# A change to a kernel

A Trainium2 kernel in Tile for eight cores. Each change is traced through the code before it is run; then its result is given, and at the end why.

## The inputs

From the reference program:

~~~python
D_MODEL = 1024
BATCH = 1
SEQ = 512
DEPTH = 1
PLE_DIM = 256
CONV_CH = 512
CONV_WIDTH = 31
ATTN_HEADS = 4
ATTN_HD = 64
ATTN_VD = 2 * ATTN_HD
ATTN_QK = ATTN_HEADS * 2 * ATTN_HD
ATTN_W = ATTN_HEADS * ATTN_VD
POOL_CH = 512
POOL_WINDOWS = (2, 4, 8, 16)
POOL_GROUPS = 4
POOL_GC = POOL_CH // POOL_GROUPS
N_BRANCH = 3
D_FF = 4 * D_MODEL
REL_BUCKETS = 32
REL_MAX_DIST = 128
Q_BLOCK = 128
EPS = 1e-6
IN_SPLITS = (CONV_CH, CONV_CH, ATTN_QK, ATTN_QK, ATTN_W, POOL_CH, N_BRANCH * D_MODEL)
D_IN = CONV_CH * 2 + ATTN_QK * 2 + ATTN_W + POOL_CH + N_BRANCH * D_MODEL
kernel_name = "hybrid_gated_conv_diffattn_pool_block"
_drawn_inputs = setup_float32
def setup_float32(seed: int = 0) -> dict:
    key = jax.random.key(0)
    ks = jax.random.split(key, 32)
    f32 = jnp.float32
    def nrm(k, shape, fan_in):
        return jax.random.normal(k, shape, f32) * (fan_in ** -0.5)
    def gain(k, shape):
        return 1.0 + 0.05 * jax.random.normal(k, shape, f32)
    def small(k, shape):
        return 0.02 * jax.random.normal(k, shape, f32)
    L = DEPTH
    return {
        "x": jax.random.normal(ks[0], (BATCH, SEQ, D_MODEL), f32),
        "p": jax.random.normal(ks[1], (DEPTH, BATCH, SEQ, PLE_DIM), f32),
        "rel_bias": 0.5 * jax.random.normal(ks[2], (REL_BUCKETS, ATTN_HEADS), f32),
        "g_pre_mix": gain(ks[3], (L, D_MODEL)),
        "w_in": nrm(ks[4], (L, D_MODEL, D_IN), D_MODEL),
        "conv_dw_w": nrm(ks[5], (L, CONV_WIDTH, 1, CONV_CH), CONV_WIDTH),
        "conv_dw_b": small(ks[6], (L, CONV_CH)),
        "conv_ln_g": gain(ks[7], (L, CONV_CH)),
        "conv_ln_b": small(ks[8], (L, CONV_CH)),
        "w_conv_out": nrm(ks[9], (L, CONV_CH, D_MODEL), CONV_CH),
        "lam_p": 0.1 * jax.random.normal(ks[10], (L, 4, ATTN_HD), f32),
        "subln_g": gain(ks[11], (L, ATTN_VD)),
        "w_attn_out": nrm(ks[12], (L, ATTN_W, D_MODEL), ATTN_W),
        "pool_w": nrm(ks[13], (L, POOL_GROUPS, POOL_GC, POOL_GC), POOL_GC),
        "pool_scale": gain(ks[14], (L, POOL_CH)),
        "w_pool_out": nrm(ks[15], (L, POOL_CH, D_MODEL), POOL_CH),
        "w_out": nrm(ks[16], (L, D_MODEL, D_MODEL), D_MODEL),
        "g_post_mix": gain(ks[17], (L, D_MODEL)),
        "g_pre_mlp": gain(ks[18], (L, D_MODEL)),
        "w_mlp_in": nrm(ks[19], (L, D_MODEL, D_FF), D_MODEL),
        "w_mlp_out": nrm(ks[20], (L, D_FF, D_MODEL), D_FF),
        "g_post_mlp": gain(ks[21], (L, D_MODEL)),
        "w_ple_proj": nrm(ks[22], (L, PLE_DIM, D_MODEL), PLE_DIM),
        "w_ple_gate": nrm(ks[23], (L, D_MODEL, D_MODEL), D_MODEL),
    }
def setup_float32(seed=0):
    import zlib
    import numpy as np
    out = dict(_drawn_inputs(seed))
    spreads = {}
    factors = {'conv_dw_b': 3.995, 'conv_ln_g': 2.897, 'conv_ln_b': 8.0}
    for name, (base, spread) in spreads.items():
        noise = np.random.default_rng([zlib.crc32(name.encode()), seed]).standard_normal(out[name].shape)
        drawn = base * np.exp(spread * noise) if base else spread * noise
        out[name] = __import__('jax').numpy.asarray(drawn.astype(out[name].dtype))
    for name, factor in factors.items():
        out[name] = (out[name] * factor).astype(out[name].dtype)
    return out
def setup_inputs():
    return {k: jnp.asarray(v).astype(jnp.bfloat16) for k, v in setup_float32(0).items()}
~~~

## The kernel

This version passes the check below. Parts that the changes do not touch are left out, as marked.

~~~python
import ml_dtypes
import numpy as np
import concourse.tile as tile
from concourse import bass, mybir
BF = mybir.dt.bfloat16
F = mybir.dt.float32
A = mybir.AluOpType
AF = mybir.ActivationFunctionType
AX = mybir.AxisListType
S = 512
D = 1024
EPS = 1e-6
ALL = ("core_a", "core_b", "hbm")
OFF_CA, OFF_CB, OFF_Q, OFF_K, OFF_V, OFF_PU, OFF_GL = 0, 512, 1024, 1536, 2048, 2560, 3072
def input_shard_spec():
    return {
        "x": (None, ALL, None),
        "p": (None, None, ALL, None),
        "rel_bias": (None, ("core_a", "core_b")),
        "pool_scale": (None, ("core_a", "core_b")),
        "conv_dw_w": (None, None, None, ALL),
        "conv_dw_b": (None, ALL),
        "w_mlp_in": (None, None, ALL),
        "w_mlp_out": (None, ALL, None),
    }
def _bucket(n):
    if n < 16:
        return n
    v = np.float32(np.log(np.float32(n) / np.float32(16))) / np.float32(np.log(128 / 16)) * np.float32(16)
    return min(16 + int(v), 31)
# ... lines 31 to 64 left out
def kernel(tc, ins, outs):
    nc = tc.nc
    V, SC, PE, GP, SY = nc.vector, nc.scalar, nc.tensor, nc.gpsimd, nc.sync
# ... lines 68 to 70 left out
    a_dr = nc.inline_tensor(a_np, name="csta")
    c_dr = nc.inline_tensor(c_np, name="cstb")
    bands_dr = nc.inline_tensor(bands_np, name="bands")
    hank = nc.dram_tensor("hankel", [1, 384], BF, kind="Internal")
    sync_dep = mybir.DependencyInfo(mybir.DependencyClass.Sync, mybir.DependencyReason.DATA)
    with tc.sbuf_pool(name="sb", bufs=1) as sb, tc.psum_pool(name="ps", bufs=8) as ps:
        def bank(nm, dt=F):
            return ps.tile([128, 512 if dt == F else 1024], dt, name=nm, tag="bk")
        def T(nm, shape, dt=BF, **kw):
            return sb.tile(shape, dt, name=nm, **kw)
        def tmp(nm):
            return sb.tile([128, 512], F, name=nm, tag="tmp", bufs=3)
        h_src = [T(f"hs{i}", [128, 128]) for i in range(4)]
        h_all = [T(f"ha{i}", [128, 8, 128]) for i in range(4)]
        g_src, g_all = [T(f"gs{i}", [128, 8, 64]) for i in range(3)], T("g_all", [128, 8, 192])
# ... lines 86 to 91 left out
        f_all = [T(f"fa{i}", [128, 8, 128 if i < 3 else 64]) for i in range(5)]
        y_src = [T(f"ys{i}", [128, 256]) for i in range(2)]
        y_all = [T(f"ya{i}", [128, 8, 256]) for i in range(2)]
        recv = [*h_all, g_all, u_all, p_all, o_all, *x1_all, *f_all, *y_all]
        with tc.collective(replica_groups=groups, shared_outs=[r[:] for r in recv], sems=len(recv) + 3) as cc, tc.manual_schedule():
            sems = list(cc.sems)
            def a2a(dst, src):
                sem = sems.pop()
                inc = cc.remote_dma_broadcast_einops(dst[:], src, remote_sem=sem, rearrange="R p S f -> S p R f")
                cc.wait_inc(sem, inc, acquire=[dst[:]])
            def gather(dst, src):
                sem = sems.pop()
                inc = cc.remote_dma_broadcast_einops(dst[:], src, remote_sem=sem, repeat="R p f -> S p R f")
                cc.wait_inc(sem, inc, acquire=[dst[:]])
            def memset(nm, shape, v, dt=BF):
                t = T(nm, shape, dt)
                V.memset(t[:], v)
                return t
            b3 = lambda ap, k: ap.rearrange("p (k t) -> p k t", k=k)
            bc = lambda ap, k: ap.unsqueeze(1).to_broadcast([128, k, 64])
            bt = lambda ap, k: ap.unsqueeze(2).to_broadcast([128, k, 64])
            xo, gpre, csa = T("xo", [128, 512]), T("gpre", [128, 512]), T("csa", [128, 640])
            SY.dma_start(out=xo[:], in_=ins["x"][0].rearrange("t (h c) -> (t h) c", h=2))
            SC.dma_start(out=gpre[:], in_=bass.AP(ins["g_pre_mix"], 0, [[0, 64], [512, 2], [1, 512]]))
            SC.dma_start(out=csa[:], in_=a_dr[:, :])
            pid = SY.partition_id()
            ident, e2, oh = csa[:, 0:128], csa[:, 128:256], csa[0:33, 256:640]
            eh = memset("eh", [128, 2], -0.5, F)
            first = T("first", [128, 1], F)
            SC.activation(first[:], eh[:, 0:1], AF.Exp)
            up = memset("up", [128, 544], 0.0)
            rel = memset("rel", [33, 1], 1.0)
            taps = memset("taps", [16, 128], 0.0)
            rows = memset("rows", [64, 128], 0.0)
            GP.dma_start(out=rel[0:32, :], in_=ins["rel_bias"][:, :])
            GP.dma_start(out=taps[0:16, 0:64], in_=ins["conv_dw_w"][0, 0:31:2, 0, :])
            GP.dma_start(out=taps[0:15, 64:128], in_=ins["conv_dw_w"][0, 1:31:2, 0, :])
            w_in = ins["w_in"][0].rearrange("(k p) f -> p k f", p=128)
            w_in6 = w_in[:, :, 0:3072].rearrange("p k (c f) -> p k c f", c=6)
            wqk, wc = T("wqk", [128, 8, 2, 64]), T("wc", [128, 8, 2, 64])
# ... lines 132 to 134 left out
            for i in range(2):
                SY.dma_start(out=wqk[:, :, i, :], in_=w_in6[:, :, 2 + i, bass.ds(pid * 64, 64)])
            for i in range(2):
                SY.dma_start(out=wc[:, :, i, :], in_=w_in6[:, :, i, bass.ds(pid * 64, 64)])
            SY.dma_start(out=cst[:], in_=c_dr[:, :])
            SY.dma_start(out=wvp[:, :, 128:192], in_=w_in6[:, :, 5, bass.ds(pid * 64, 64)])
            warm = bank("warm")
            def heat(n):
                for _ in range(n):
                    PE.matmul(warm[:], lhsT=up[:, 0:128], rhs=up[:, 0:512], start=True, stop=True)
            heat(6)
            npow = [0]
            def power(o, i, n, scale=None, after=None):
                npow[0] += 1
                rows_ = o.shape[0]
                v = T(f"pw{npow[0]}", [128, n], F)
                if scale is None:
                    V.tensor_scalar(v[0:rows_, :], i, EPS, None, op0=A.add)
                else:
                    V.tensor_scalar(v[0:rows_, :], i, scale, EPS, op0=A.mult, op1=A.add)
                GP.tensor_tensor(o, v[0:rows_, :], eh[0:rows_, 0:n], op=A.pow)
                if after is not None:
                    V.tensor_scalar(o, o, after, None, op0=A.mult)
            xsq, msh = T("xsq", [128, 512]), T("msh", [128, 1], F)
            SC.activation(xsq[:], xo[:], AF.Square, scale=1.0 / 32, accum_out=msh[:])
            xg = T("xg", [128, 512])
            V.tensor_tensor(xg[:], xo[:], gpre[:], op=A.mult)
            pairf = T("pairf", [128, 128], F)
            V.tensor_copy(pairf[:], e2)
            ms_ps = bank("ms_ps")
            PE.matmul(ms_ps[:, 0:1], lhsT=pairf[:], rhs=msh[:], start=True, stop=True)
            rsx = T("rsx", [128, 1], F)
            power(rsx[:], ms_ps[:, 0:1], 1)
            b_ps = bank("b_ps")
            PE.matmul(b_ps[0:1, 0:384], lhsT=rel[:], rhs=oh, start=True, stop=True)
            b_row = T("b_row", [1, 384])
            SC.copy(b_row[:], b_ps[0:1, 0:384])
            SY.dma_start(out=hank[:, :], in_=b_row[:])
            dgx = T("dgx", [128, 128])
            V.tensor_scalar(dgx[:], ident, rsx[:], None, op0=A.mult)
            heat(2)
            ht_ps = bank("ht_ps")
            for c in range(4):
                PE.matmul(ht_ps[:, c * 128:(c + 1) * 128], lhsT=xg[:, c * 128:(c + 1) * 128], rhs=dgx[:], start=True, stop=True)
            for c in range(4):
                src = ht_ps[:, c * 128:(c + 1) * 128].rearrange("p (t h) -> p h t", h=2)
                dst = h_src[c][:].rearrange("p (h t) -> p h t", h=2)
                if c % 2:
                    SC.copy(dst, src)
                else:
                    V.tensor_copy(dst, src)
# ... lines 186 to 207 left out
            def held(ins_, n=3):
                if len(flight) >= n:
                    tc.add_manual_dep(ins_.ins, flight[-n].ins.name, sync_dep, reason="keep the DMA queue short")
                flight.append(ins_)
            def load_w(nm, src, kt, n, step):
                w = T(nm, [128, kt, n])
                v = src.rearrange("(k p) f -> p k f", p=128)
                for i in range(0, kt, step):
                    held(SY.dma_start(out=w[:, i:i + step, :], in_=v[:, i:i + step, :]))
                return w
            v_gl = w_in[:, :, bass.ds(pid * 384 + OFF_GL, 384)]
            for i in range(0, 8, 2):
                held(SY.dma_start(out=wgl[:, i:i + 2, :], in_=v_gl[:, i:i + 2, :]))
            pw = T("pw", [64, 128])
            held(SY.dma_start(out=pw[:], in_=ins["pool_w"][0].rearrange("g c d -> (g c) d")[bass.ds(pid * 64, 64), :]))
            wpo = load_w("wpo", ins["w_pool_out"][0], 4, D, 1)
            wco = load_w("wco", ins["w_conv_out"][0], 4, D, 1)
            wao = load_w("wao", ins["w_attn_out"][0], 4, D, 1)
            wo = T("wo", [128, 8, D])
            wo_v = ins["w_out"][0].rearrange("(k p) f -> p k f", p=128)
            for i in range(4):
                for kk in (0, 4):
                    held(SY.dma_start(out=wo[:, kk:kk + 4, i * 256:(i + 1) * 256], in_=wo_v[:, kk:kk + 4, i * 256:(i + 1) * 256]))
            held(SY.dma_start(out=p_own[:], in_=ins["p"][0, 0]))
            w1 = load_w("w1", ins["w_mlp_in"][0], 8, 512, 2)
            w2, wpp, wpg = T("w2", [128, 4, D]), T("wpp", [128, 2, D]), T("wpg", [128, 8, D])
            wpg_v = ins["w_ple_gate"][0].rearrange("(k p) f -> p k f", p=128)
            def load_gate(r):
                for k in r:
                    held(SY.dma_start(out=wpg[:, k, :], in_=wpg_v[:, k, :]))
            def load_rest(after):
                w2_v = ins["w_mlp_out"][0].rearrange("(k p) f -> p k f", p=128)
                for k in range(4):
                    ld = SY.dma_start(out=w2[:, k, :], in_=w2_v[:, k, :])
                    if k == 0:
                        tc.add_manual_dep(ld.ins, after.ins.name, sync_dep, reason="exchanges first")
                    held(ld)
                wpp_v = ins["w_ple_proj"][0].rearrange("(k p) f -> p k f", p=128)
                for k in range(2):
                    held(SY.dma_start(out=wpp[:, k, :], in_=wpp_v[:, k, :]))
                load_gate(range(8))
            qT, kT = memset("qT", [128, S], 0.0), memset("kT", [128, S], 0.0)
            neg512, ones1 = memset("neg512", [128, 128], -1.0 / 512), memset("ones1", [128, 128], 1.0)
            onesh = memset("onesh", [64, 128], 0.5)
            c512, c128 = memset("c512", [128, 1], 1.0 / 512), memset("c128", [128, 1], 1.0 / 128)
            c4096, c1024 = memset("c4096", [128, 1], 1.0 / 4096), memset("c1024", [128, 1], 1.0 / 1024)
            tp_ps = bank("tp_ps", BF)
            PE.transpose(tp_ps[:, 0:16], taps[:], ident[0:16, 0:16])
            wt = T("wt", [128, 16], F)
            V.tensor_copy(wt[:], tp_ps[:, 0:16])
            dg = T("dg", [128, 16, 64])
            V.tensor_tensor(dg[:], e2h.unsqueeze(1).to_broadcast([128, 16, 64]),
                            wt[:].unsqueeze(2).to_broadcast([128, 16, 64]), op=A.mult)
            xT_ps = bank("xT_ps", BF)
            for c in range(4):
                PE.transpose(xT_ps[:, c * 128:(c + 1) * 128], xo[:, c * 128:(c + 1) * 128], ident)
            xT = T("xT", [128, 512])
            V.tensor_copy(xT[:].rearrange("p (h c t) -> p c h t", h=2, c=4), xT_ps[:, 0:512].rearrange("p (c t h) -> p c h t", h=2, c=4))
            heat(4)
            def block(t, w, m0, m1, r):
                for i in r:
                    PE.matmul(t[:], lhsT=w[:, korder[i], m0:m1], rhs=h_of(korder[i]), start=i == 0, stop=i == 7)
            wqk_f, wc_f = wqk[:].rearrange("p k c f -> p k (c f)"), wc[:].rearrange("p k c f -> p k (c f)")
            qk, cab = bank("qk"), bank("cab")
            block(qk, wqk_f, 0, 128, range(8))
            SC.activation(qT[0:64, :], qk[0:64, :], AF.Copy, scale=0.125)
            V.tensor_copy(kT[0:64, :], qk[64:128, :])
            block(cab, wc_f, 0, 128, range(8))
            nm, pr, sm, rc, dgi, s_ps = {}, {}, {}, {}, {}, {}
            def scores(i):
                n = (i + 1) * 128
                s_ps[i] = s = bank("s_ps")
                PE.matmul(s[:, 0:n], lhsT=qT[:, i * 128:(i + 1) * 128], rhs=kT[:, 0:n], start=True, stop=False)
                if i:
                    PE.matmul(s[:, n - 256:n], lhsT=anti, rhs=hsb[:], start=False, stop=True)
                else:
                    PE.matmul(s[:, 0:128], lhsT=anti, rhs=hsb[:, 128:256], start=False, stop=True)
            def rowmax(i):
                n = (i + 1) * 128
                nm[i] = T(f"nm{i}", [128, 1], F)
                V.tensor_reduce(nm[i][:], s_ps[i][:, 0:n], axis=AX.X, op=A.max, negate=True)
            def expo(i):
                n = (i + 1) * 128
                pr[i], sm[i] = T(f"pr{i}", [128, n]), T(f"sm{i}", [128, 1], F)
                SC.activation(pr[i][:], s_ps[i][:, 0:n], AF.Exp, bias=nm[i][:], accum_out=sm[i][:])
            def recip(i):
                rc[i], dgi[i] = T(f"rc{i}", [128, 1], F), T(f"dg{i}", [128, 128])
                V.reciprocal(rc[i][:], sm[i][:])
                V.tensor_scalar(dgi[i][:], ident, rc[i][:], None, op0=A.mult)
# ... lines 297 to 310 left out
            def vp_mm(t):
                vps[t] = bank("vp_ps")
                for i, k in enumerate(korder):
                    for hh in range(2):
                        PE.matmul(vps[t][hh * 64:hh * 64 + 64, 0:192], lhsT=h_of(k)[:, 2 * t + hh, :], rhs=wvp[:, k, :], start=i == 0, stop=i == 7)
# ... lines 316 to 341 left out
            def p_mm(i):
                pts[i] = bank("pt_ps")
                for j in range(i + 1):
                    PE.matmul(pts[i][:, j * 128:(j + 1) * 128], lhsT=pr[i][:, j * 128:(j + 1) * 128], rhs=dgi[i][:], start=True, stop=True)
            def p_ev(i):
                n = (i + 1) * 128
                pt[i] = T(f"pt{i}", [128, n])
                if i % 2:
                    SC.copy(pt[i][:], pts[i][:, 0:n])
                else:
                    V.tensor_copy(pt[i][:], pts[i][:, 0:n])
            o_ps = bank("o_ps")
            def pv(i):
                for j in range(i + 1):
                    PE.matmul(o_ps[:, i * 128:(i + 1) * 128], lhsT=vp[:, j, 0:128], rhs=pt[i][:, j * 128:(j + 1) * 128], start=j == 0, stop=j == i)
# ... lines 357 to 378 left out
            for j in range(4):
                bd = bands[:, 0:128] if j else bands[:, 144:272]
                PE.matmul(pp[0:64, j * 128:(j + 1) * 128], lhsT=vp[:, j, 128:192], rhs=bd, start=True, stop=j == 0)
                if j:
                    PE.matmul(pp[0:64, j * 128:j * 128 + 16], lhsT=vp[:, j - 1, 128:192], rhs=bands[:, 128:144], start=False, stop=True)
            p_mix = T("p_mix", [64, 512])
            SC.copy(p_mix[:], pp[0:64, :])
            def bcast(nm, r, by=None):
                d = T(nm + "_d", [64, 64])
                V.tensor_scalar(d[:], ident[0:64, 0:64], r, None, op0=A.mult)
                t = bank(nm)
                PE.matmul(t[:, 0:64], lhsT=by[:] if by is not None else ones1[0:64, :], rhs=d[:], start=True, stop=True)
                return t[:, 0:64]
            gl = {}
            def gate_mm(i, r):
                if i not in gl:
                    gl[i] = bank("gl")
                block(gl[i], wgl, i * 128, (i + 1) * 128, r)
            def gate_act(i):
                SC.activation(g_src[i][:], gl[i][:].rearrange("p (s t) -> p s t", s=8), AF.Tanh, scale=0.5)
                sem, dst = sems.pop(), g_all[:, :, i * 64:(i + 1) * 64]
                inc = cc.remote_dma_broadcast_einops(dst, g_src[i][:], remote_sem=sem, rearrange="R p S f -> S p R f")
                cc.wait_inc(sem, inc, acquire=[dst])
            gate_mm(0, range(4))
            p2 = bank("p2")
            PE.matmul(p2[:], lhsT=pw[:], rhs=p_mix[:], start=True, stop=True)
            SC.activation(p_src[:].rearrange("p s t -> p (s t)"), p2[:], AF.Copy, scale=col("pool_scale"))
            a2a(p_all, p_src[:])
            xc = bank("xc")
            for i in range(4):
                o = xc[:, i * 64:(i + 1) * 64]
                PE.matmul(o, lhsT=e_even, rhs=u_all[:, 2 * i, :], start=True, stop=False)
                PE.matmul(o, lhsT=e_odd, rhs=u_all[:, 2 * i + 1, :], start=False, stop=False)
                PE.matmul(o, lhsT=neg512[:], rhs=usum[:], start=False, stop=True)
            sqc, xcs = T("sqc", [128, 256]), T("xcs", [128, 256], F)
            SC.activation(sqc[:], xc[:, 0:256], AF.Square)
            V.tensor_tensor(b3(xcs[:], 4), b3(xc[:, 0:256], 4), bt(lngh[:, 0:4], 4), op=A.mult)
            gate_mm(0, range(4, 8))
            gate_act(0)
            va = bank("va")
            for i in range(4):
# ... lines 420 to 422 left out
            oc, osq = T("oc", [128, 256], F), T("osq", [128, 256])
            V.scalar_tensor_tensor(b3(oc[:], 4), o_all[:, 1:8:2, :], nlam[:], o_all[:, 0:8:2, :], op0=A.mult, op1=A.add)
            SC.activation(osq[:], oc[:], AF.Square)
            gate_mm(1, range(8))
            gate_act(1)
            rvb = bcast("rvb", rv[:])
            os_ps = bank("os_ps")
            for j in range(2):
                PE.matmul(os_ps[:, j:j + 1], lhsT=osq[:, j * 128:(j + 1) * 128], rhs=c128[:], start=True, stop=True)
            z, zt, cs = T("z", [128, 256]), T("zt", [128, 256]), T("cs", [128, 256])
            V.tensor_tensor(b3(z[:], 4), b3(xcs[:], 4), bc(rvb, 4), op=A.mult)
            ors, od = T("ors", [128, 2], F), T("od", [128, 2, 128])
            power(ors[:], os_ps[:, 0:2], 2)
            for i in range(4):
                V.tensor_scalar(z[:, i * 64:(i + 1) * 64], z[:, i * 64:(i + 1) * 64], lngh[:, 4 + i:5 + i], None, op0=A.add)
            SC.activation(zt[:], z[:], AF.Tanh)
            for j in range(2):
                V.tensor_scalar(od[:, j, :], ident, ors[:, j:j + 1], None, op0=A.mult)
            gate_mm(2, range(8))
            gate_act(2)
            gates = g_all[:].rearrange("p r f -> p (r f)")
            pms = T("pms", [128, 256])
            V.tensor_tensor(b3(pms[:], 4), p_all[:, 0:8:2, :], p_all[:, 1:8:2, :], op=A.add)
            V.scalar_tensor_tensor(cs[:], zt[:], 1.0, z[:], op0=A.add, op1=A.mult)
            ob_ps = bank("ob_ps")
            PE.matmul(ob_ps[:, 0:256], lhsT=ones1[:], rhs=od[:].rearrange("p h t -> p (h t)"), start=True, stop=True)
            on = T("on", [128, 256])
            V.scalar_tensor_tensor(on[:], oc[:], g08[:], ob_ps[:, 0:256], op0=A.mult, op1=A.mult)
            def project(t, w, act, kt, r=range(8), d0=0):
                for d in r:
                    for k in range(kt):
                        PE.matmul(t[:, (d - d0) * 64:(d - d0 + 1) * 64], lhsT=w[:, k, d * 128:(d + 1) * 128], rhs=act[:, k * 64:(k + 1) * 64], start=k == 0, stop=k == kt - 1)
            yp, yc, ya = bank("yp"), bank("yc"), [bank("ya0"), bank("ya1")]
            project(yp, wpo, pms, 4)
            project(yc, wco, cs, 4)
            for i in range(2):
                project(ya[i], wao, on, 4, range(4 * i, 4 * i + 4), 4 * i)
            m1, m2, m3, mg = T("m1", [128, 512]), T("m2", [128, 512]), T("m3", [128, 512]), T("mg", [128, 512])
            for i in range(2):
                sl = slice(i * 256, i * 256 + 256)
                V.scalar_tensor_tensor(m2[:, sl], gates[:, 1024 + i * 256:1280 + i * 256], 1.0, yp[:, sl], op0=A.add, op1=A.mult)
                V.scalar_tensor_tensor(m1[:, sl], gates[:, i * 256:256 + i * 256], 1.0, yc[:, sl], op0=A.add, op1=A.mult)
                V.tensor_tensor(m1[:, sl], m1[:, sl], m2[:, sl], op=A.add)
                V.scalar_tensor_tensor(m3[:, sl], gates[:, 512 + i * 256:768 + i * 256], 1.0, ya[i][:, 0:256], op0=A.add, op1=A.mult)
                V.tensor_tensor(mg[:, sl], m3[:, sl], m1[:, sl], op=A.add)
            mo, ss = [bank(f"mo{q}") for q in range(4)], bank("ss")
            msq, mgp = T("msq", [128, 512]), tmp("mgp")
            def mo_stat(q):
                for k in (2 * q, 2 * q + 1):
                    PE.matmul(ss[0:64, 0:1], lhsT=msq[:, k * 64:(k + 1) * 64], rhs=c4096[:], start=k == 0, stop=k == 7)
            def mo_mm(q, ks):
                for k in ks:
                    for d in (2 * q, 2 * q + 1):
                        PE.matmul(mo[q][:, (d % 2) * 64:(d % 2) * 64 + 64], lhsT=wo[:, k, d * 128:(d + 1) * 128], rhs=mg[:, k * 64:(k + 1) * 64], start=k == 0 and d % 2 == 0, stop=k == 7 and d % 2 == 1)
            def w1_gain(r):
                for k in r:
                    V.tensor_scalar(w1[:, k, :], w1[:, k, :], col("g_pre_mlp")[:, k:k + 1], None, op0=A.mult)
            for q in range(4):
                mo_mm(q, range(4))
            for q in range(4):
                mo_mm(q, range(4, 8))
                sl = slice(q * 128, q * 128 + 128)
                SC.activation(msq[:, sl], mo[q][:, 0:128], AF.Square)
                V.tensor_tensor(b3(mgp[:, sl], 2), b3(mo[q][:, 0:128], 2), bt(col("g_post_mix")[:, 2 * q:2 * q + 2], 2), op=A.mult)
                if q:
                    mo_stat(q - 1)
            mo_stat(3)
            r1 = T("r1", [64, 1], F)
            power(r1[:], ss[0:64, 0:1], 1)
            w1_gain(range(0, 2))
            pt_p = bank("pt_p", BF)
            for k in range(2):
                PE.transpose(pt_p[:, k * 64:(k + 1) * 64], p_own[:, k * 128:(k + 1) * 128], ident[0:64, 0:64])
            heat(3)
            r1b = bcast("r1b", r1[:], onesh)
            heat(8)
            t1, x1sq = tmp("t1"), T("x1sq", [128, 512])
            blk = lambda t, k: t[k // 2][:, (k % 2) * 64:(k % 2) * 64 + 64]
            pT, pjs, c1 = T("pT", [128, 128]), T("pjs", [128, 512]), tmp("c1")
            SC.copy(pT[:], pt_p[:, 0:128])
            for i in range(4):
                sl = slice(i * 128, (i + 1) * 128)
                V.tensor_tensor(b3(t1[:, sl], 2), b3(mgp[:, sl], 2), bc(r1b, 2), op=A.mult)
                x1_ins = V.tensor_tensor(x1_src[i][:], t1[:, sl], xT[:, sl], op=A.add)
                gather(x1_all[i], x1_src[i][:])
            load_rest(x1_ins)
            w1_gain(range(2, 8))
            x1t_ps, s2 = bank("x1t_ps", BF), bank("s2")
            for k in range(8):
                hh = (k // 4) * 64
                PE.transpose(x1t_ps[hh:hh + 64, (k % 4) * 128:(k % 4 + 1) * 128], blk(x1_src, k), ident)
            for i in range(4):
                SC.activation(x1sq[:, i * 128:(i + 1) * 128], x1_src[i][:], AF.Square)
            SC.copy(c1[:], x1t_ps[:, 0:512])
            x1g = tmp("x1g")
            def x1_gate(r):
                for k in r:
                    for hh in range(2):
                        PE.matmul(x1g_ps[hh * 64:hh * 64 + 64, :], lhsT=blk(x1_src, k), rhs=wpg[:, k, hh * 512:(hh + 1) * 512], start=k == 0, stop=k == 7)
            a_sb = T("a_sb", [128, 4, 512])
            hid = [bank(f"hid{b}") for b in range(4)]
            def h_mm(b, k):
                rhs = x1_all[k // 2][:, :, (k % 2) * 64:(k % 2) * 64 + 64]
                PE.matmul(hid[b][:], lhsT=w1[:, k, b * 128:(b + 1) * 128], rhs=rhs, start=k == 0, stop=k == 7)
# ... lines 527 to 529 left out
            for b in range(4):
                for k in range(4, 8):
                    h_mm(b, k)
                rl = sb.tile([128, 512], BF, name="rl", bufs=2)
                SC.activation(rl[:], hid[b][:], AF.Relu)
                V.tensor_tensor(a_sb[:, b, :], rl[:], rl[:], op=A.mult)
            for k in range(8):
                for hh in (0, 64):
                    PE.matmul(s2[hh:hh + 64, 0:1], lhsT=x1sq[:, k * 64:(k + 1) * 64], rhs=c1024[:], start=k == 0, stop=k == 7)
            v2, e3 = T("v2", [128, 1], F), T("e3", [128, 1], F)
            V.tensor_scalar(v2[:], s2[:, 0:1], EPS, None, op0=A.add)
            V.scalar_tensor_tensor(e3[:], v2[:], EPS, v2[:], op0=A.mult, op1=A.mult)
            fsq, fg = T("fsq", [128, 512]), T("fg", [128, 512])
            fsum = {}
            pieces = ((0, 1), (2, 3), (4, 5), (6,), (7,))
            def f_mm(d):
                i = min(d // 2, 3) + (d == 7)
                o = (d - pieces[i][0]) * 64
                for h2 in range(2 if d == 7 else 1):
                    sl = slice(h2 * 256, h2 * 256 + 256) if d == 7 else slice(0, 512)
                    n = (sl.stop - sl.start) // 64
                    fp = bank("fp")
                    for k in range(4):
                        PE.matmul(fp[:, 0:n * 64], lhsT=w2[:, k, d * 128:(d + 1) * 128], rhs=a_sb[:, k, sl], start=k == 0, stop=k == 3)
                    dst = f_src[i][:, sl.start // 64:sl.stop // 64, o:o + 64]
                    src = fp[:, 0:n * 64].rearrange("p (s t) -> p s t", s=n)
                    if (d + h2) % 2:
                        V.tensor_copy(dst, src)
                    else:
                        SC.copy(dst, src)
                if d == pieces[i][-1]:
                    a2a(f_all[i], f_src[i][:])
            def f_sum(i):
                n = 64 * len(pieces[i])
                o = pieces[i][0] * 64
                if i < 2:
                    t = T("fsum", [128, 128], F, bufs=2)
                    V.tensor_reduce(t[:], f_all[i][:].rearrange("p r f -> p f r"), axis=AX.X, op=A.add)
                else:
                    t = bank("fsum")
                    for r in range(8):
                        PE.matmul(t[:, 0:n], lhsT=ident, rhs=f_all[i][:, r, :], start=r == 0, stop=r == 7)
                SC.activation(fsq[:, o:o + n], t[:, 0:n], AF.Square)
                V.tensor_tensor(b3(fg[:, o:o + n], n // 64), b3(t[:, 0:n], n // 64), bt(col("g_post_mlp")[:, pieces[i][0]:pieces[i][-1] + 1], n // 64), op=A.mult)
            def f_stat(i):
                for k in pieces[i]:
                    for hh in (0, 64):
                        PE.matmul(s3[hh:hh + 64, 0:1], lhsT=fsq[:, k * 64:(k + 1) * 64], rhs=c1024[:], start=k == 0, stop=k == 7)
            def f_gate(i):
                for k in pieces[i]:
                    for hh in range(2):
                        PE.matmul(fgg[hh * 64:hh * 64 + 64, :], lhsT=fg[:, k * 64:(k + 1) * 64], rhs=wpg[:, k, hh * 512:(hh + 1) * 512], start=k == 0, stop=k == 7)
            def f_tr(i):
                for k in pieces[i]:
                    hh = (k // 4) * 64
                    PE.transpose(fgt[hh:hh + 64, (k % 4) * 128:(k % 4 + 1) * 128], fg[:, k * 64:(k + 1) * 64], ident)
            def f_use(i):
                f_stat(i)
                f_gate(i)
                f_tr(i)
            for d in range(4):
                f_mm(d)
            f_sum(0)
            pj = bank("pj")
            for k in range(2):
                for hh in range(2):
                    PE.matmul(pj[hh * 64:hh * 64 + 64, :], lhsT=pT[:, k * 64:(k + 1) * 64], rhs=wpp[:, k, hh * 512:(hh + 1) * 512], start=k == 0, stop=k == 1)
            SC.activation(pjs[:], pj[:], AF.Copy, scale=0.5)
            f_mm(4)
            f_mm(5)
            f_sum(1)
            f_mm(6)
            f_mm(7)
            V.tensor_tensor(c1[:], c1[:], pjs[:], op=A.add)
            s3, fgg, fgt, x1g_ps = bank("s3"), bank("fgg"), bank("fgt", BF), bank("x1g_ps")
            f_use(0)
            f_use(1)
            f_sum(2)
            x1_gate(range(3))
            f_use(2)
            x1_gate(range(3, 6))
            f_sum(3)
            x1_gate(range(6, 8))
            f_use(3)
            f_sum(4)
            SC.copy(x1g[:], x1g_ps[:])
            f_use(4)
            v3, r3 = T("v3", [128, 1], F), T("r3", [128, 1], F)
            V.tensor_scalar(v3[:], s3[:, 0:1], e3[:], None, op0=A.add)
            GP.tensor_tensor(r3[:], v3[:], eh[:, 0:1], op=A.pow)
            pre, gt, pr2, x2 = tmp("pre"), T("gt", [128, 512]), T("pr2y", [128, 512]), T("x2", [128, 512])
            hv = [slice(0, 256), slice(256, 512)]
            ov = out[0].rearrange("(r t) (h n) -> h t r n", t=64, h=2)
            for i, sl in enumerate(hv):
                V.scalar_tensor_tensor(pre[:, sl], fgg[:, sl], r3[:], x1g[:, sl], op0=A.mult, op1=A.add)
                SC.activation(gt[:, sl], pre[:, sl], AF.Tanh, scale=0.5)
                V.scalar_tensor_tensor(x2[:, sl], fgt[:, sl], r3[:], c1[:, sl], op0=A.mult, op1=A.add)
                V.tensor_tensor(pr2[:, sl], gt[:, sl], pjs[:, sl], op=A.mult)
                V.tensor_tensor(y_src[i][:], pr2[:, sl], x2[:, sl], op=A.add)
                gather(y_all[i], y_src[i][:])
                for hh in range(2):
                    (SC if i and hh else SY).dma_start(out=ov[hh][:, :, sl], in_=y_all[i][hh * 64:hh * 64 + 64, :, :])
~~~

## The check

Each version is built for the chip and then run in the instruction-level simulator with its race detector on. The run must end, and the outputs must be finite and agree with the reference within bounds. A version can fail by a data race, a semaphore race, a deadlock, NaN or inf, wrong values, a read of memory that it has not written, or a refusal by the build. The simulator fills memory that was never written with NaN and refuses most reads of bytes that still belong to an earlier tile. Tile gives a tile its slot at its first write; tiles of one tag take their slots in the order in which the code first writes them, while other ready work may be reordered; a deadlock over slots is found when the kernel is built. The race detector takes semaphore waits and drains, with what follows from them, as order. Queue order serves between TensorE's matmuls and transposes, except in the row-tile case below; on another engine it does not order a compute instruction's write after an earlier compute instruction's read, whatever the distance. It also counts as data races, when nothing orders them, two engines on one PSUM bank and 32-partition quadrant, reads included; two matmuls from different row tiles of one tiling mode into one bank and quadrant; and two Pool instructions in which different Q7 cores both read or both write the same 16 partitions, the cores being counted from each operand's start partition. A wait on an engine's compute instruction covers its earlier compute instructions. Most reads of SBUF or PSUM bytes last written under another tensor's name are refused, padding included.

## Change 1, to the kernel above

~~~diff
--- before.py
+++ after.py
@@ -110,15 +110,16 @@
             b3 = lambda ap, k: ap.rearrange("p (k t) -> p k t", k=k)
             bc = lambda ap, k: ap.unsqueeze(1).to_broadcast([128, k, 64])
             bt = lambda ap, k: ap.unsqueeze(2).to_broadcast([128, k, 64])
-            xo, gpre, csa = T("xo", [128, 512]), T("gpre", [128, 512]), T("csa", [128, 640])
+            xo, gpre, csa, oh = T("xo", [128, 512]), T("gpre", [128, 512]), T("csa", [128, 256]), T("oh", [33, 384])
             SY.dma_start(out=xo[:], in_=ins["x"][0].rearrange("t (h c) -> (t h) c", h=2))
-            SC.dma_start(out=gpre[:], in_=bass.AP(ins["g_pre_mix"], 0, [[0, 64], [512, 2], [1, 512]]))
-            SC.dma_start(out=csa[:], in_=a_dr[:, :])
-            pid = SY.partition_id()
-            ident, e2, oh = csa[:, 0:128], csa[:, 128:256], csa[0:33, 256:640]
-            eh = memset("eh", [128, 2], -0.5, F)
+            SY.dma_start(out=csa[:], in_=a_dr[:, 0:256])
+            GP.dma_start(out=gpre[:], in_=bass.AP(ins["g_pre_mix"], 0, [[0, 64], [512, 2], [1, 512]]))
+            ident, e2 = csa[:, 0:128], csa[:, 128:256]
+            eh = memset("eh", [128, 64], -0.5, F)
             first = T("first", [128, 1], F)
             SC.activation(first[:], eh[:, 0:1], AF.Exp)
+            SC.dma_start(out=oh[:], in_=a_dr[0:33, 256:640])
+            pid = SY.partition_id()
             up = memset("up", [128, 544], 0.0)
             rel = memset("rel", [33, 1], 1.0)
             taps = memset("taps", [16, 128], 0.0)
@@ -166,7 +167,7 @@
             rsx = T("rsx", [128, 1], F)
             power(rsx[:], ms_ps[:, 0:1], 1)
             b_ps = bank("b_ps")
-            PE.matmul(b_ps[0:1, 0:384], lhsT=rel[:], rhs=oh, start=True, stop=True)
+            PE.matmul(b_ps[0:1, 0:384], lhsT=rel[:], rhs=oh[:], start=True, stop=True)
             b_row = T("b_row", [1, 384])
             SC.copy(b_row[:], b_ps[0:1, 0:384])
             SY.dma_start(out=hank[:, :], in_=b_row[:])
@@ -225,11 +226,13 @@
             wao = load_w("wao", ins["w_attn_out"][0], 4, D, 1)
             wo = T("wo", [128, 8, D])
             wo_v = ins["w_out"][0].rearrange("(k p) f -> p k f", p=128)
-            for i in range(4):
-                for kk in (0, 4):
-                    held(SY.dma_start(out=wo[:, kk:kk + 4, i * 256:(i + 1) * 256], in_=wo_v[:, kk:kk + 4, i * 256:(i + 1) * 256]))
-            held(SY.dma_start(out=p_own[:], in_=ins["p"][0, 0]))
-            w1 = load_w("w1", ins["w_mlp_in"][0], 8, 512, 2)
+            def load_wo(kk, after=None):
+                for i in range(4):
+                    ld = SY.dma_start(out=wo[:, kk:kk + 4, i * 256:(i + 1) * 256], in_=wo_v[:, kk:kk + 4, i * 256:(i + 1) * 256])
+                    if i == 0 and after is not None:
+                        tc.add_manual_dep(ld.ins, after.ins.name, sync_dep, reason="exchanges first")
+                    held(ld)
+            load_wo(0)
             w2, wpp, wpg = T("w2", [128, 4, D]), T("wpp", [128, 2, D]), T("wpg", [128, 8, D])
             wpg_v = ins["w_ple_gate"][0].rearrange("(k p) f -> p k f", p=128)
             def load_gate(r):
@@ -248,9 +251,8 @@
                 load_gate(range(8))
             qT, kT = memset("qT", [128, S], 0.0), memset("kT", [128, S], 0.0)
             neg512, ones1 = memset("neg512", [128, 128], -1.0 / 512), memset("ones1", [128, 128], 1.0)
-            onesh = memset("onesh", [64, 128], 0.5)
             c512, c128 = memset("c512", [128, 1], 1.0 / 512), memset("c128", [128, 1], 1.0 / 128)
-            c4096, c1024 = memset("c4096", [128, 1], 1.0 / 4096), memset("c1024", [128, 1], 1.0 / 1024)
+            c4096, c1024 = memset("c4096", [128, 128], 1.0 / 4096), memset("c1024", [128, 1], 1.0 / 1024)
             tp_ps = bank("tp_ps", BF)
             PE.transpose(tp_ps[:, 0:16], taps[:], ident[0:16, 0:16])
             wt = T("wt", [128, 16], F)
@@ -269,10 +271,11 @@
                     PE.matmul(t[:], lhsT=w[:, korder[i], m0:m1], rhs=h_of(korder[i]), start=i == 0, stop=i == 7)
             wqk_f, wc_f = wqk[:].rearrange("p k c f -> p k (c f)"), wc[:].rearrange("p k c f -> p k (c f)")
             qk, cab = bank("qk"), bank("cab")
-            block(qk, wqk_f, 0, 128, range(8))
+            for w, t, r in ((wqk_f, qk, (0, 2)), (wc_f, cab, (0, 2)), (wqk_f, qk, (2, 4)), (wc_f, cab, (2, 4)), (wqk_f, qk, (4, 8))):
+                block(t, w, 0, 128, range(*r))
             SC.activation(qT[0:64, :], qk[0:64, :], AF.Copy, scale=0.125)
             V.tensor_copy(kT[0:64, :], qk[64:128, :])
-            block(cab, wc_f, 0, 128, range(8))
+            block(cab, wc_f, 0, 128, range(4, 8))
             nm, pr, sm, rc, dgi, s_ps = {}, {}, {}, {}, {}, {}
             def scores(i):
                 n = (i + 1) * 128
@@ -395,10 +398,11 @@
                     gl[i] = bank("gl")
                 block(gl[i], wgl, i * 128, (i + 1) * 128, r)
             def gate_act(i):
-                SC.activation(g_src[i][:], gl[i][:].rearrange("p (s t) -> p s t", s=8), AF.Tanh, scale=0.5)
+                act = SC.activation(g_src[i][:], gl[i][:].rearrange("p (s t) -> p s t", s=8), AF.Tanh, scale=0.5)
                 sem, dst = sems.pop(), g_all[:, :, i * 64:(i + 1) * 64]
                 inc = cc.remote_dma_broadcast_einops(dst, g_src[i][:], remote_sem=sem, rearrange="R p S f -> S p R f")
                 cc.wait_inc(sem, inc, acquire=[dst])
+                return act
             gate_mm(0, range(4))
             p2 = bank("p2")
             PE.matmul(p2[:], lhsT=pw[:], rhs=p_mix[:], start=True, stop=True)
@@ -439,7 +443,9 @@
             for j in range(2):
                 V.tensor_scalar(od[:, j, :], ident, ors[:, j:j + 1], None, op0=A.mult)
             gate_mm(2, range(8))
-            gate_act(2)
+            load_wo(4, gate_act(2))
+            w1 = load_w("w1", ins["w_mlp_in"][0], 8, 512, 2)
+            held(SY.dma_start(out=p_own[:], in_=ins["p"][0, 0]))
             gates = g_all[:].rearrange("p r f -> p (r f)")
             pms = T("pms", [128, 256])
             V.tensor_tensor(b3(pms[:], 4), p_all[:, 0:8:2, :], p_all[:, 1:8:2, :], op=A.add)
@@ -452,24 +458,26 @@
                 for d in r:
                     for k in range(kt):
                         PE.matmul(t[:, (d - d0) * 64:(d - d0 + 1) * 64], lhsT=w[:, k, d * 128:(d + 1) * 128], rhs=act[:, k * 64:(k + 1) * 64], start=k == 0, stop=k == kt - 1)
-            yp, yc, ya = bank("yp"), bank("yc"), [bank("ya0"), bank("ya1")]
-            project(yp, wpo, pms, 4)
-            project(yc, wco, cs, 4)
+            yp, ya, yc = [None, None], [None, None], [None, None]
+            m1, m2, m3, mg, yps = [T(n, [128, 512]) for n in ("m1", "m2", "m3", "mg", "yps")]
             for i in range(2):
-                project(ya[i], wao, on, 4, range(4 * i, 4 * i + 4), 4 * i)
-            m1, m2, m3, mg = T("m1", [128, 512]), T("m2", [128, 512]), T("m3", [128, 512]), T("mg", [128, 512])
-            for i in range(2):
-                sl = slice(i * 256, i * 256 + 256)
-                V.scalar_tensor_tensor(m2[:, sl], gates[:, 1024 + i * 256:1280 + i * 256], 1.0, yp[:, sl], op0=A.add, op1=A.mult)
-                V.scalar_tensor_tensor(m1[:, sl], gates[:, i * 256:256 + i * 256], 1.0, yc[:, sl], op0=A.add, op1=A.mult)
-                V.tensor_tensor(m1[:, sl], m1[:, sl], m2[:, sl], op=A.add)
+                r, sl = range(4 * i, 4 * i + 4), slice(i * 256, i * 256 + 256)
+                yp[i], ya[i], yc[i] = bank("yp"), bank("ya"), bank("yc")
+                project(yp[i], wpo, pms, 4, r, 4 * i)
+                SC.copy(yps[:, sl], yp[i][:, 0:256])
+                project(ya[i], wao, on, 4, r, 4 * i)
+                project(yc[i], wco, cs, 4, r, 4 * i)
+                GP.tensor_tensor(m2[:, sl], gates[:, 1024 + i * 256:1280 + i * 256], yps[:, sl], op=A.mult)
+                GP.tensor_tensor(m2[:, sl], m2[:, sl], yps[:, sl], op=A.add)
                 V.scalar_tensor_tensor(m3[:, sl], gates[:, 512 + i * 256:768 + i * 256], 1.0, ya[i][:, 0:256], op0=A.add, op1=A.mult)
-                V.tensor_tensor(mg[:, sl], m3[:, sl], m1[:, sl], op=A.add)
+                V.scalar_tensor_tensor(m1[:, sl], gates[:, i * 256:256 + i * 256], 1.0, yc[i][:, 0:256], op0=A.add, op1=A.mult)
+                V.tensor_tensor(m1[:, sl], m1[:, sl], m3[:, sl], op=A.add)
+                V.tensor_tensor(mg[:, sl], m1[:, sl], m2[:, sl], op=A.add)
             mo, ss = [bank(f"mo{q}") for q in range(4)], bank("ss")
             msq, mgp = T("msq", [128, 512]), tmp("mgp")
             def mo_stat(q):
                 for k in (2 * q, 2 * q + 1):
-                    PE.matmul(ss[0:64, 0:1], lhsT=msq[:, k * 64:(k + 1) * 64], rhs=c4096[:], start=k == 0, stop=k == 7)
+                    PE.matmul(ss[:, 0:64], lhsT=c4096[:], rhs=msq[:, k * 64:(k + 1) * 64], start=k == 0, stop=k == 7)
             def mo_mm(q, ks):
                 for k in ks:
                     for d in (2 * q, 2 * q + 1):
@@ -487,14 +495,14 @@
                 if q:
                     mo_stat(q - 1)
             mo_stat(3)
-            r1 = T("r1", [64, 1], F)
-            power(r1[:], ss[0:64, 0:1], 1)
+            r1v, r1b = T("r1v", [128, 64], F), T("r1b", [128, 64], F)
+            V.tensor_scalar(r1v[:], ss[:, 0:64], EPS, 4.0, op0=A.add, op1=A.mult)
+            GP.tensor_tensor(r1b[:], r1v[:], eh[:], op=A.pow)
             w1_gain(range(0, 2))
             pt_p = bank("pt_p", BF)
             for k in range(2):
                 PE.transpose(pt_p[:, k * 64:(k + 1) * 64], p_own[:, k * 128:(k + 1) * 128], ident[0:64, 0:64])
-            heat(3)
-            r1b = bcast("r1b", r1[:], onesh)
+            warm = bank("warm")
             heat(8)
             t1, x1sq = tmp("t1"), T("x1sq", [128, 512])
             blk = lambda t, k: t[k // 2][:, (k % 2) * 64:(k % 2) * 64 + 64]
@@ -502,7 +510,7 @@
             SC.copy(pT[:], pt_p[:, 0:128])
             for i in range(4):
                 sl = slice(i * 128, (i + 1) * 128)
-                V.tensor_tensor(b3(t1[:, sl], 2), b3(mgp[:, sl], 2), bc(r1b, 2), op=A.mult)
+                V.tensor_tensor(b3(t1[:, sl], 2), b3(mgp[:, sl], 2), bc(r1b[:], 2), op=A.mult)
                 x1_ins = V.tensor_tensor(x1_src[i][:], t1[:, sl], xT[:, sl], op=A.add)
                 gather(x1_all[i], x1_src[i][:])
             load_rest(x1_ins)
@@ -553,22 +561,25 @@
                         PE.matmul(fp[:, 0:n * 64], lhsT=w2[:, k, d * 128:(d + 1) * 128], rhs=a_sb[:, k, sl], start=k == 0, stop=k == 3)
                     dst = f_src[i][:, sl.start // 64:sl.stop // 64, o:o + 64]
                     src = fp[:, 0:n * 64].rearrange("p (s t) -> p s t", s=n)
-                    if (d + h2) % 2:
+                    if d in (1, 3) or (d == 7 and h2 == 0):
                         V.tensor_copy(dst, src)
                     else:
                         SC.copy(dst, src)
                 if d == pieces[i][-1]:
                     a2a(f_all[i], f_src[i][:])
-            def f_sum(i):
+            fst = {}
+            def f_red(i):
                 n = 64 * len(pieces[i])
-                o = pieces[i][0] * 64
-                if i < 2:
+                if i < 4:
                     t = T("fsum", [128, 128], F, bufs=2)
-                    V.tensor_reduce(t[:], f_all[i][:].rearrange("p r f -> p f r"), axis=AX.X, op=A.add)
+                    V.tensor_reduce(t[:, 0:n], f_all[i][:].rearrange("p r f -> p f r"), axis=AX.X, op=A.add)
                 else:
                     t = bank("fsum")
                     for r in range(8):
                         PE.matmul(t[:, 0:n], lhsT=ident, rhs=f_all[i][:, r, :], start=r == 0, stop=r == 7)
+                fst[i] = t
+            def f_post(i):
+                n, o, t = 64 * len(pieces[i]), pieces[i][0] * 64, fst[i]
                 SC.activation(fsq[:, o:o + n], t[:, 0:n], AF.Square)
                 V.tensor_tensor(b3(fg[:, o:o + n], n // 64), b3(t[:, 0:n], n // 64), bt(col("g_post_mlp")[:, pieces[i][0]:pieces[i][-1] + 1], n // 64), op=A.mult)
             def f_stat(i):
@@ -589,41 +600,50 @@
                 f_tr(i)
             for d in range(4):
                 f_mm(d)
-            f_sum(0)
+            f_red(0)
             pj = bank("pj")
             for k in range(2):
                 for hh in range(2):
                     PE.matmul(pj[hh * 64:hh * 64 + 64, :], lhsT=pT[:, k * 64:(k + 1) * 64], rhs=wpp[:, k, hh * 512:(hh + 1) * 512], start=k == 0, stop=k == 1)
             SC.activation(pjs[:], pj[:], AF.Copy, scale=0.5)
             f_mm(4)
+            f_post(0)
             f_mm(5)
-            f_sum(1)
+            f_red(1)
             f_mm(6)
+            f_post(1)
             f_mm(7)
             V.tensor_tensor(c1[:], c1[:], pjs[:], op=A.add)
             s3, fgg, fgt, x1g_ps = bank("s3"), bank("fgg"), bank("fgt", BF), bank("x1g_ps")
             f_use(0)
             f_use(1)
-            f_sum(2)
             x1_gate(range(3))
+            f_red(2)
+            f_post(2)
+            f_red(3)
+            f_post(3)
+            f_red(4)
+            f_post(4)
             f_use(2)
-            x1_gate(range(3, 6))
-            f_sum(3)
-            x1_gate(range(6, 8))
             f_use(3)
-            f_sum(4)
+            f_stat(4)
+            x1_gate(range(3, 8))
             SC.copy(x1g[:], x1g_ps[:])
-            f_use(4)
+            f_gate(4)
+            f_tr(4)
             v3, r3 = T("v3", [128, 1], F), T("r3", [128, 1], F)
             V.tensor_scalar(v3[:], s3[:, 0:1], e3[:], None, op0=A.add)
             GP.tensor_tensor(r3[:], v3[:], eh[:, 0:1], op=A.pow)
             pre, gt, pr2, x2 = tmp("pre"), T("gt", [128, 512]), T("pr2y", [128, 512]), T("x2", [128, 512])
+            fs_ = m3
             hv = [slice(0, 256), slice(256, 512)]
+            for i, sl in enumerate(hv):
+                SC.activation(fs_[:, sl], fgt[:, sl], AF.Copy, scale=r3[:])
+                V.scalar_tensor_tensor(pre[:, sl], fgg[:, sl], r3[:], x1g[:, sl], op0=A.mult, op1=A.add)
+                SC.activation(gt[:, sl], pre[:, sl], AF.Tanh, scale=0.5)
+                GP.tensor_tensor(x2[:, sl], fs_[:, sl], c1[:, sl], op=A.add)
             ov = out[0].rearrange("(r t) (h n) -> h t r n", t=64, h=2)
             for i, sl in enumerate(hv):
-                V.scalar_tensor_tensor(pre[:, sl], fgg[:, sl], r3[:], x1g[:, sl], op0=A.mult, op1=A.add)
-                SC.activation(gt[:, sl], pre[:, sl], AF.Tanh, scale=0.5)
-                V.scalar_tensor_tensor(x2[:, sl], fgt[:, sl], r3[:], c1[:, sl], op0=A.mult, op1=A.add)
                 V.tensor_tensor(pr2[:, sl], gt[:, sl], pjs[:, sl], op=A.mult)
                 V.tensor_tensor(y_src[i][:], pr2[:, sl], x2[:, sl], op=A.add)
                 gather(y_all[i], y_src[i][:])
~~~

### Trace

1. The hunks, in order.
 - Prologue: `csa` shrinks to [128,256]. `oh` becomes its own [33,384] tile, loaded by the ScalarE queue. `gpre` moves to the Pool queue, `eh` widens to [128,64], and `pid` moves down.
 - `b_ps` matmul: takes `oh[:]`.
 - Loads: `wo` is split into `load_wo(0)` and a later `load_wo(4, ...)`. The loads of `w1` and `p_own` move after `gate_act(2)`.
 - Constants: `onesh` is removed, and `c4096` becomes [128,128].
 - `qk`/`cab`: their matmuls are interleaved in pieces.
 - `gate_act` returns its activation.
 - Projections: `yp` and `yc` become per-half banks, as `ya` already was. A new tile `yps` appears, and `m2` is computed on GpSimd.
 - Norm: `ss` becomes [128,64], with new `r1v` and `r1b`. The `r1b` bank goes, and a second `warm` bank appears.
 - Tail: evacuation engines change. `f_sum` splits into `f_red` and `f_post`, and pieces 2 and 3 move to VectorE. `f_use` is reordered.
 - End: `fs_ = m3` is written by ScalarE, and `x2` is computed by GpSimd.

2. Prologue coverage. `csa` is filled by `a_dr[:, 0:256]`, and the printed readers are `ident` = 0:128 and `e2` = 128:256. `oh` is filled whole by `a_dr[0:33, 256:640]`, which is 33 rows of 384 columns, the same numbers the old view `csa[0:33, 256:640]` named. The matmul contracts 33 rows of `rel` with 33 rows of `oh`. `_constants` is left out, but the slice of it is unchanged. `pid` is assigned before its first printed use, the `wqk` loads. `gpre` keeps its access pattern and is a plain load, so the Pool queue may carry it.

3. `eh` at 64 columns. `power` reads `eh[0:rows_, 0:n]` with n of 1 or 2, `first` reads column 0, and the new reader takes all 64. The memset covers [128,64], so no column is unwritten.

4. Interleaved `qk` and `cab`. Does any partial sum get cleared? The trips are qk k-index 0–1 (start at 0), cab 0–1 (start at 0), qk 2–3, cab 2–3, qk 4–7 (stop at 7), then cab 4–7 after the evacuations. The Trainium skill's PSUM page says that a starting matmul clears the bits of its own 2 KiB bank on the quadrants it writes. `qk` and `cab` are separate full-bank tiles, so neither start touches the other. Each index 0..7 occurs exactly once per tile. `wc` is needed earlier, but its load sits on the sync queue behind only `wqk` and waits on no matmul.

5. The late loads. Is there a cycle through `tc.add_manual_dep(ld.ins, after.ins.name, ...)`? The first `wo[:, 4:8, ...]` load waits for the tanh of `gate_act(2)`. That tanh needs `gl[2]`, from `wgl` and the h tiles, and `wgl` is loaded much earlier on the same queue. `held` adds a wait on the DMA three places back, always an earlier one. So every edge points backward.
 Readers: `mo_mm(q, range(4))` reads rows 0:4 from `load_wo(0)`, and `mo_mm(q, range(4, 8))` reads the second half. Both are traced after their loads. `w1` is first read by `w1_gain(range(0, 2))`, and `p_own` by the `pt_p` transposes, again after the moved loads. Column blocks i = 0..3 of 256 cover D = 1024 for both halves.

6. Projections. For i = 0, `r` is 0..3 and d0 = 0; for i = 1, `r` is 4..7 and d0 = 4. Columns are therefore (d−d0)*64, 0 to 255 in each bank, and all readers take `[:, 0:256]`. `start` fires at k = 0 of each d, after the preceding 64-column group finished its k = 3, so a cleared bit costs nothing.
 Arithmetic: `m2 = gate*yps`, then `m2 + yps`, which is (gate+1)*yp. `m1` and `m3` keep their formulas, and `mg = m1 + m3 + m2`. The extra rounding is to bf16 on one branch, the size of rounding the neighbouring tiles already have.

7. GpSimd legality. The skill's GPSIMD page bars that engine from PSUM. `gates` and `m2` are SBUF, and `yps` is the SBUF copy made by `SC.copy(yps[:, sl], yp[i][:, 0:256])`. The second instruction reads what the first wrote. Both start at partition 0, so each core handles its own 16 partitions, and Tile records the dependence through `m2`. `gates` covers `g_all` across all three gate exchanges; each has `cc.wait_inc(sem, inc, acquire=[dst])` over its slice, and the GpSimd read overlaps all three slices.

8. PSUM slots around here, eight in tag `bk`. First-write order is yp, ya, yc, yp, ya, yc, mo0..3, ss, pt_p, warm, x1t_ps. The four `mo` banks need two of the six projection banks freed. `yp` goes after the ScalarE copy, and `ya`, `yc` after `m3`, `m1`; none of these reads `mo`. With mo0..3, ss, pt_p and warm there are seven live at most, against eight before with the old `warm` and the `r1b` bank.
 Does `heat` see the new `warm`? The name is rebound in `kernel`'s own scope and `heat` looks it up when called, so `heat(8)` writes the new tile. The old tile's last printed write is `heat(4)`; its release frees a slot for the attention phase rather than taking one. Calls in left-out lines before this point would still use the old tile.

9. The norm. `PE.matmul(ss[:, 0:64], lhsT=c4096[:], rhs=msq[:, k * 64:(k + 1) * 64], ...)` contracts 128 channels and gives, in each of 128 rows, the token sum over 4096. k runs 0..7 over q = 0..3, with start at 0 and stop at 7. The old form gave a token column, then a 0.5 broadcast. The new one gives ((ss+EPS)*4)^-0.5 = 0.5*(ss+EPS)^-0.5, the same factor. The pow reads SBUF tiles `r1v` and `eh`. `bc(r1b[:], 2)` is [128,2,64] and matches `b3(mgp[:, sl], 2)`.

10. Tail reductions. Widths are 128, 128, 128, 64, 64. For i = 3, `t[:, 0:n]` is 64 columns written and `f_post` reads 64, so stale columns of the reused slot stay unread. The `fsum` tag has two buffers: red(0), red(1), post(0), post(1) all precede red(2). Then red(2), post(2), red(3), post(3) follow. The third tile needs only post(0) finished, which is earlier on both engines.
 Cross-core order: VectorE blocks in `f_red(0)` after its d = 3 evacuation, and exchange 0 was launched after d = 1. In `f_red(1)` it waits for exchange 1, launched after d = 3. The VectorE evacuation at d = 7 comes later and feeds only exchange 4. ScalarE meets `f_post(0)` after d = 4, with exchange 0 again already sent. No core waits for something a peer sends only after its own wait.

11. Final accumulations. `s3` receives k = 0..7 in order through use(0), use(1), use(2), use(3), then `f_stat(4)` with k = 7. `fgg` gets k = 0..6, then 7 in `f_gate(4)`. `x1g_ps` gets 0..2, then 3..7, and is copied afterwards. Banks live are s3, fgg, fgt, x1g_ps and fsum of piece 4, five in all plus draining `fp`. The groups interleaved across `s3`, `fgg` and `x1g_ps` are in different banks, and the two `hh` halves inside each are on different quadrants.

12. The output end. `fs_` is `m3`, whose last earlier reader is the `m1 + m3` add; Tile sees that same tile and orders the ScalarE write after it. `AF.Copy` with a per-partition scale already appears for `p_src`, and step 3's `eh` column supplies `r3`. The GpSimd add takes `fs_` and `c1`, both SBUF; bf16 and fp32 inputs mix there, which the Trainium skill does not discuss for this engine. `c1` keeps its `tmp` slot: first writes are mgp, t1, c1, x1g, pre, so x1g takes mgp's slot and pre takes t1's, both finished. `x2` is still fgt*r3 + c1, with one extra bf16 rounding.

13. Space: `yps` adds 1024 bytes per partition, `r1v` and `r1b` 512, and `eh` and `c4096` about 250 each. `onesh` and the removed `r1b_d` return some 384. The growth is under 2 KiB, and the full total cannot be formed from the printed lines. Exchanges pop the same number of semaphores.

14. Weighing. No printed line yields a fault. The riskiest new access is GpSimd reading exchanged gates with projected values; it closes at the `SC.copy` into `yps` and the `acquire=[dst]` waits. Remaining doubt lies in left-out users of altered constants and in the mixed-dtype Pool add. The forecast is a pass.

Verdict before the run: it passes the check (chance of passing: 83 in 100).

### Result

The version passed the check.

## Why change 1 passed

A near version deadlocked:

~~~text
concourse.bass_interp.DeadlockException: Deadlock detected!
Tile pre_1163 (needed by I-1169, InstTensorScalarPtr from kernel.py::642) is waiting for a slot of tag 'tmp' of pool 'sb' (bufs=3); all of that tag's slots are held by c1_875, fscaled_1167, x1g_928.
If the tiles on a line above must be live at the same time, raise bufs= for their tag or give some of them another tag.
Core 0, ins I-1170, InstActivation from kernel.py::643 deadlocked waiting for instruction I-1169, InstTensorScalarPtr from kernel.py::642 to complete in instruction I-1170
[cut]
~~~

From that version to this one:

~~~diff
--- before.py
+++ after.py
@@ -636,5 +636,5 @@
             GP.tensor_tensor(r3[:], v3[:], eh[:, 0:1], op=A.pow)
             pre, gt, pr2, x2 = tmp("pre"), T("gt", [128, 512]), T("pr2y", [128, 512]), T("x2", [128, 512])
-            fs_ = tmp("fscaled")
+            fs_ = m3
             hv = [slice(0, 256), slice(256, 512)]
             for i, sl in enumerate(hv):
~~~

The tightest place is the end of the kernel, where tag `tmp` has three slots (`bufs=3`). Its tiles are first written in the order mgp, t1, c1, x1g, pre. Thus x1g reuses mgp's slot and pre reuses t1's; both old tiles have had their last read. `fs_ = m3` keeps it so: the scaled copy goes into a tile with its own slot, whose last earlier reader is `V.tensor_tensor(m1[:, sl], m1[:, sl], m3[:, sl], op=A.add)`.

The near version had `fs_ = tmp("fscaled")`, first written before pre. It took t1's slot, and the message lists the three holders: c1_875, fscaled_1167, x1g_928. All are needed through the second half: x1g by the second `pre`, fscaled and c1 by the second `x2` add. That add needs the second `fs_` write, which follows the first Tanh in ScalarE's code order. The Tanh is I-1170, reported waiting for I-1169, which writes pre. x1g waits for pre directly, since the second `pre` reads it; fscaled and c1 wait for pre only through that queue edge. So no holder could be released for the slot pre needs.

The rule comes from the settings given and the message: a slot is taken at first write and kept until the tile's last access.

The trace in hindsight. Step 12 decided it: it counted the `tmp` first writes, found pre in t1's finished slot, and saw that `m3` is free after its add. Step 14 instead ranks the GpSimd read of gates as riskiest.

Step 4 is false in "behind only `wqk`": the `xo` and `csa` loads also precede `wc` on the sync queue. Its finding stands, since neither waits on a matmul.

The pass settles, for the simulator, the mixed bf16 and fp32 Pool add of step 12 and the left-out users of changed constants in step 14. Steps 2, 8 and 13 leaned partly on left-out lines and said so. Chip behaviour of that add is not run.

To carry over. When a change adds a temporary beside others of one tag, list that tag's first writes in code order against `bufs` and ask which holder can end before the next write. When it borrows an old tile instead, find that tile's last reader.
